# Attention value products: a queue of pending products that crosses units and blocks, and new buffer tags for the transposed weights, compressed scores and block outputs

A Trainium2 kernel in Tile, reviewed for correctness before it was run.

## The reference

~~~python
import jax, jax.numpy as jnp
from jax import lax
import numpy as np
D_MODEL = 1024
BATCH = 1
SEQ = 1024
DEPTH = 2
HEAD_DIM = 64
NSA_HEADS = 8
NSA_KV_HEADS = 2
CMP_LEN = 32
CMP_STRIDE = 16
SEL_LEN = 64
SEL_TOPK = 16
NSA_WINDOW = 512
SWA_HEADS = 8
SWA_KV_HEADS = 2
SWA_WINDOW = 128
Q_BLOCK = 128
MLSTM_HEADS = 4
MLSTM_QK_DIM = 128
MLSTM_V_DIM = 256
MLSTM_CHUNK = 64
CONV_WIDTH = 4
FFN_HIDDEN = -(-8 * D_MODEL // (3 * 256)) * 256
RMS_EPS = 1e-6
NEG_INF = -1e30
FORCE_SCORE = 1e9
NSA_REP = NSA_HEADS // NSA_KV_HEADS
SWA_REP = SWA_HEADS // SWA_KV_HEADS
AB_SPLITS = (NSA_HEADS * HEAD_DIM,) + (NSA_KV_HEADS * HEAD_DIM,) * 6 + (NSA_HEADS * 3, SWA_HEADS * HEAD_DIM, SWA_KV_HEADS * HEAD_DIM, SWA_KV_HEADS * HEAD_DIM)
AB_IN = sum(AB_SPLITS)
AB_MIX = (NSA_HEADS + SWA_HEADS) * HEAD_DIM
C_SPLITS = (2 * MLSTM_HEADS * MLSTM_QK_DIM, MLSTM_HEADS * MLSTM_V_DIM, MLSTM_HEADS * MLSTM_V_DIM, MLSTM_HEADS, MLSTM_HEADS)
C_IN = sum(C_SPLITS)
C_MIX = MLSTM_HEADS * MLSTM_V_DIM
kernel_name = 'nsa_swasink_mlstm_hybrid'
def _split(z, sizes):
    idx = np.cumsum(np.array(sizes))[:-1].tolist()
    return jnp.split(z, idx, axis=-1)
def rmsnorm(x, g):
    xf = x.astype(jnp.float32)
    y = xf * lax.rsqrt(jnp.mean(xf * xf, axis=-1, keepdims=True) + RMS_EPS)
    return (y * g.astype(jnp.float32)).astype(x.dtype)
def swiglu(x, wg, wu, wd):
    return (jax.nn.silu(x @ wg) * (x @ wu)) @ wd
def masked_softmax(logits, mask):
    p = jax.nn.softmax(jnp.where(mask, logits, NEG_INF), axis=-1)
    return jnp.where(mask, p, 0.0)
def selection_map(seq):
    nc = (seq - CMP_LEN) // CMP_STRIDE + 1
    ns = seq // SEL_LEN
    cs = np.arange(nc, dtype=np.int32)[:, None] * CMP_STRIDE
    ss = np.arange(ns, dtype=np.int32)[None, :] * SEL_LEN
    return ((cs < ss + SEL_LEN) & (cs + CMP_LEN > ss)).astype(np.float32)
def compress_kv(kv, pos, w1, w2):
    b, t = kv.shape[:2]
    nc = (t - CMP_LEN) // CMP_STRIDE + 1
    idx = np.arange(nc, dtype=np.int32)[:, None] * CMP_STRIDE + np.arange(CMP_LEN, dtype=np.int32)[None, :]
    blk = kv[:, idx] + pos[None, None, :, None, :]
    blk = blk.transpose(0, 3, 1, 2, 4).reshape(b, kv.shape[2], nc, CMP_LEN * HEAD_DIM)
    return jax.nn.silu(blk @ w1) @ w2
def nsa_attention(q, kc, vc, ksel, vsel, kwin, vwin, gates):
    b, t = q.shape[:2]
    nc = kc.shape[2]
    nb = t // Q_BLOCK
    ns = t // SEL_LEN
    topk = min(SEL_TOPK, ns)
    scale = HEAD_DIM ** -0.5
    sel_map = jnp.asarray(selection_map(t))
    cmp_end = jnp.asarray(np.arange(nc, dtype=np.int32) * CMP_STRIDE + CMP_LEN - 1)
    ksb = ksel.reshape(b, ns, SEL_LEN, NSA_KV_HEADS, HEAD_DIM).transpose(0, 3, 1, 2, 4)
    vsb = vsel.reshape(b, ns, SEL_LEN, NSA_KV_HEADS, HEAD_DIM).transpose(0, 3, 1, 2, 4)
    pad = ((0, 0), (NSA_WINDOW, 0), (0, 0), (0, 0))
    kwp = jnp.pad(kwin, pad)
    vwp = jnp.pad(vwin, pad)
    span = NSA_WINDOW + Q_BLOCK
    gather = jax.vmap(jax.vmap(lambda kb, ix: kb[ix]))
    blocks = jnp.arange(ns, dtype=jnp.int32)
    def block(n):
        start = n * Q_BLOCK
        qb = lax.dynamic_slice_in_dim(q, start, Q_BLOCK, axis=1).transpose(0, 2, 3, 1, 4)
        gb = lax.dynamic_slice_in_dim(gates, start, Q_BLOCK, axis=1).transpose(0, 2, 3, 1, 4)
        tq = start + jnp.arange(Q_BLOCK, dtype=jnp.int32)
        s = jnp.einsum('bgrtd,bgcd->bgrtc', qb, kc).astype(jnp.float32) * scale
        p_c = masked_softmax(s, cmp_end[None, :] <= tq[:, None])
        o_c = jnp.einsum('bgrtc,bgcd->bgrtd', p_c.astype(vc.dtype), vc)
        imp = jnp.einsum('bgrtc,cs->bgts', p_c, sel_map)
        cur = tq // SEL_LEN
        valid = blocks[None, :] * SEL_LEN <= tq[:, None]
        forced = (blocks[None, :] == 0) | (blocks[None, :] == cur[:, None]) | (blocks[None, :] == cur[:, None] - 1)
        score = jnp.where(forced, FORCE_SCORE, jnp.where(valid, imp, NEG_INF))
        top_s, top_i = lax.top_k(score, topk)
        kg = gather(ksb, top_i)
        vg = gather(vsb, top_i)
        kpos = top_i[..., None] * SEL_LEN + jnp.arange(SEL_LEN, dtype=jnp.int32)
        m_s = (top_s > NEG_INF * 0.5)[..., None] & (kpos <= tq[:, None, None])
        m_s = m_s.reshape(b, NSA_KV_HEADS, 1, Q_BLOCK, topk * SEL_LEN)
        s = jnp.einsum('bgrtd,bgtkjd->bgrtkj', qb, kg).astype(jnp.float32) * scale
        p_s = masked_softmax(s.reshape(b, NSA_KV_HEADS, NSA_REP, Q_BLOCK, topk * SEL_LEN), m_s)
        o_s = jnp.einsum('bgrtm,bgtmd->bgrtd', p_s.astype(vg.dtype), vg.reshape(b, NSA_KV_HEADS, Q_BLOCK, topk * SEL_LEN, HEAD_DIM))
        kw = lax.dynamic_slice_in_dim(kwp, start, span, axis=1)
        vw = lax.dynamic_slice_in_dim(vwp, start, span, axis=1)
        sp = start - NSA_WINDOW + jnp.arange(span, dtype=jnp.int32)
        m_w = (sp[None, :] >= 0) & (sp[None, :] <= tq[:, None]) & (tq[:, None] - sp[None, :] < NSA_WINDOW)
        s = jnp.einsum('bgrtd,bsgd->bgrts', qb, kw).astype(jnp.float32) * scale
        p_w = masked_softmax(s, m_w)
        o_w = jnp.einsum('bgrts,bsgd->bgrtd', p_w.astype(vw.dtype), vw)
        o = gb[..., 0:1] * o_c + gb[..., 1:2] * o_s + gb[..., 2:3] * o_w
        return o.transpose(0, 3, 1, 2, 4).reshape(b, Q_BLOCK, NSA_HEADS * HEAD_DIM)
    out = lax.map(block, jnp.arange(nb, dtype=jnp.int32))
    return out.transpose(1, 0, 2, 3).reshape(b, t, NSA_HEADS * HEAD_DIM)
def swa_sink_attention(q, k, v, sinks):
    b, t = q.shape[:2]
    nb = t // Q_BLOCK
    span = SWA_WINDOW + Q_BLOCK
    scale = HEAD_DIM ** -0.5
    pad = ((0, 0), (SWA_WINDOW, 0), (0, 0), (0, 0))
    kp = jnp.pad(k, pad)
    vp = jnp.pad(v, pad)
    sink = sinks.astype(jnp.float32).reshape(1, SWA_KV_HEADS, SWA_REP, 1, 1)
    def block(n):
        start = n * Q_BLOCK
        qb = lax.dynamic_slice_in_dim(q, start, Q_BLOCK, axis=1).transpose(0, 2, 3, 1, 4)
        kb = lax.dynamic_slice_in_dim(kp, start, span, axis=1)
        vb = lax.dynamic_slice_in_dim(vp, start, span, axis=1)
        tq = start + jnp.arange(Q_BLOCK, dtype=jnp.int32)
        sp = start - SWA_WINDOW + jnp.arange(span, dtype=jnp.int32)
        mask = (sp[None, :] >= 0) & (sp[None, :] <= tq[:, None]) & (tq[:, None] - sp[None, :] < SWA_WINDOW)
        logits = jnp.where(mask, jnp.einsum('bgrtd,bsgd->bgrts', qb, kb).astype(jnp.float32) * scale, NEG_INF)
        mx = jnp.maximum(logits.max(axis=-1, keepdims=True), sink)
        e = jnp.exp(logits - mx)
        p = e / (e.sum(axis=-1, keepdims=True) + jnp.exp(sink - mx))
        o = jnp.einsum('bgrts,bsgd->bgrtd', p.astype(vb.dtype), vb)
        return o.transpose(0, 3, 1, 2, 4).reshape(b, Q_BLOCK, SWA_HEADS * HEAD_DIM)
    out = lax.map(block, jnp.arange(nb, dtype=jnp.int32))
    return out.transpose(1, 0, 2, 3).reshape(b, t, SWA_HEADS * HEAD_DIM)
def nsa_swa_mixer(h, w_in, gate_bias, pos_k, pos_v, ck_w1, ck_w2, cv_w1, cv_w2, sinks, w_out):
    b, t, _ = h.shape
    qa, kc, vc, ks, vs, kw, vw, g, qb, kb, vb = _split(h @ w_in, AB_SPLITS)
    kv = lambda a: a.reshape(b, t, NSA_KV_HEADS, HEAD_DIM)
    qa = qa.reshape(b, t, NSA_KV_HEADS, NSA_REP, HEAD_DIM)
    kc = compress_kv(kv(kc), pos_k, ck_w1, ck_w2)
    vc = compress_kv(kv(vc), pos_v, cv_w1, cv_w2)
    gates = jax.nn.sigmoid(g + gate_bias).reshape(b, t, NSA_KV_HEADS, NSA_REP, 3)
    o_a = nsa_attention(qa, kc, vc, kv(ks), kv(vs), kv(kw), kv(vw), gates)
    qb = qb.reshape(b, t, SWA_KV_HEADS, SWA_REP, HEAD_DIM)
    kb = kb.reshape(b, t, SWA_KV_HEADS, HEAD_DIM)
    vb = vb.reshape(b, t, SWA_KV_HEADS, HEAD_DIM)
    o_b = swa_sink_attention(qb, kb, vb, sinks)
    return jnp.concatenate([o_a, o_b], axis=-1) @ w_out
def causal_depthwise_conv(x, w, bias):
    ch = x.shape[-1]
    y = lax.conv_general_dilated(x, w[:, None, :].astype(x.dtype), window_strides=(1,), padding=((CONV_WIDTH - 1, 0),), dimension_numbers=('NWC', 'WIO', 'NWC'), feature_group_count=ch)
    return y + bias
def mlstm_chunkwise(q, k, v, logi, logf):
    b, nh, t, dk = q.shape
    dv = v.shape[-1]
    L = MLSTM_CHUNK
    nc = t // L
    def chunks(a):
        return jnp.moveaxis(a.reshape(a.shape[:2] + (nc, L) + a.shape[3:]), 2, 0)
    causal = jnp.tril(jnp.ones((L, L), dtype=bool))
    def step(carry, inp):
        C, n, m = carry
        qc, kc, vc, ic, fc = inp
        bcum = jnp.cumsum(fc, axis=-1)
        a = bcum + m[..., None]
        D = jnp.where(causal, bcum[..., :, None] - bcum[..., None, :] + ic[..., None, :], -jnp.inf)
        mt = jnp.maximum(a, D.max(axis=-1))
        w_inter = jnp.exp(a - mt)
        S = jnp.einsum('bhtd,bhsd->bhts', qc, kc) * jnp.exp(D - mt[..., None])
        num = w_inter[..., None] * jnp.einsum('bhtd,bhdv->bhtv', qc, C) + jnp.einsum('bhts,bhsv->bhtv', S, vc)
        den = w_inter * jnp.einsum('bhtd,bhd->bht', qc, n) + S.sum(axis=-1)
        hc = num / jnp.maximum(jnp.abs(den), jnp.exp(-mt))[..., None]
        bl = bcum[..., -1]
        wl = bl[..., None] - bcum + ic
        m_new = jnp.maximum(bl + m, wl.max(axis=-1))
        decay = jnp.exp(bl + m - m_new)
        w = jnp.exp(wl - m_new[..., None])
        C_new = decay[..., None, None] * C + jnp.einsum('bhs,bhsd,bhsv->bhdv', w, kc, vc)
        n_new = decay[..., None] * n + jnp.einsum('bhs,bhsd->bhd', w, kc)
        return (C_new, n_new, m_new), hc
    init = (jnp.zeros((b, nh, dk, dv), jnp.float32), jnp.zeros((b, nh, dk), jnp.float32), jnp.zeros((b, nh), jnp.float32))
    _, hs = lax.scan(step, init, (chunks(q), chunks(k), chunks(v), chunks(logi), chunks(logf)))
    return jnp.moveaxis(hs, 0, 2).reshape(b, nh, t, dv)
def mlstm_mixer(h, w_in, conv_w, conv_b, igate_bias, fgate_bias, w_out):
    b, t, _ = h.shape
    qk, v, og, ig, fg = _split(h @ w_in, C_SPLITS)
    qk = jax.nn.silu(causal_depthwise_conv(qk, conv_w, conv_b))
    q, k = jnp.split(qk, 2, axis=-1)
    def heads(a, d):
        return a.reshape(b, t, MLSTM_HEADS, d).transpose(0, 2, 1, 3).astype(jnp.float32)
    q = heads(q, MLSTM_QK_DIM)
    k = heads(k, MLSTM_QK_DIM) * (MLSTM_QK_DIM ** -0.5)
    v = heads(v, MLSTM_V_DIM)
    logi = (ig + igate_bias).astype(jnp.float32).transpose(0, 2, 1)
    logf = jax.nn.log_sigmoid((fg + fgate_bias).astype(jnp.float32)).transpose(0, 2, 1)
    hh = mlstm_chunkwise(q, k, v, logi, logf)
    hh = hh.transpose(0, 2, 1, 3).reshape(b, t, C_MIX).astype(h.dtype) * jax.nn.sigmoid(og)
    return hh @ w_out
def setup_inputs(seed: int = 0) -> dict:
    key = jax.random.key(seed)
    ks = jax.random.split(key, 24)
    ne = (DEPTH + 1) // 2
    no = DEPTH // 2
    def nrm(k, shape, scale):
        return jax.random.normal(k, shape, jnp.float32) * scale
    qk_ch = 2 * MLSTM_HEADS * MLSTM_QK_DIM
    return {
        'x': nrm(ks[0], (BATCH, SEQ, D_MODEL), 1.0),
        'norm_mix': 1.0 + nrm(ks[1], (DEPTH, D_MODEL), 0.02),
        'norm_ffn': 1.0 + nrm(ks[2], (DEPTH, D_MODEL), 0.02),
        'ffn_w_gate': nrm(ks[3], (DEPTH, D_MODEL, FFN_HIDDEN), D_MODEL ** -0.5),
        'ffn_w_up': nrm(ks[4], (DEPTH, D_MODEL, FFN_HIDDEN), D_MODEL ** -0.5),
        'ffn_w_down': nrm(ks[5], (DEPTH, FFN_HIDDEN, D_MODEL), FFN_HIDDEN ** -0.5),
        'ab_w_in': nrm(ks[6], (ne, D_MODEL, AB_IN), D_MODEL ** -0.5),
        'ab_gate_bias': nrm(ks[7], (ne, NSA_HEADS * 3), 0.1),
        'nsa_pos_k': nrm(ks[8], (ne, CMP_LEN, HEAD_DIM), 0.1),
        'nsa_pos_v': nrm(ks[9], (ne, CMP_LEN, HEAD_DIM), 0.1),
        'nsa_cmp_k_w1': nrm(ks[10], (ne, CMP_LEN * HEAD_DIM, HEAD_DIM), (CMP_LEN * HEAD_DIM) ** -0.5),
        'nsa_cmp_k_w2': nrm(ks[11], (ne, HEAD_DIM, HEAD_DIM), HEAD_DIM ** -0.5),
        'nsa_cmp_v_w1': nrm(ks[12], (ne, CMP_LEN * HEAD_DIM, HEAD_DIM), (CMP_LEN * HEAD_DIM) ** -0.5),
        'nsa_cmp_v_w2': nrm(ks[13], (ne, HEAD_DIM, HEAD_DIM), HEAD_DIM ** -0.5),
        'swa_sinks': nrm(ks[14], (ne, SWA_HEADS), 0.5),
        'ab_w_out': nrm(ks[15], (ne, AB_MIX, D_MODEL), AB_MIX ** -0.5),
        'c_w_in': nrm(ks[16], (no, D_MODEL, C_IN), D_MODEL ** -0.5),
        'c_conv_w': nrm(ks[17], (no, CONV_WIDTH, qk_ch), CONV_WIDTH ** -0.5),
        'c_conv_b': nrm(ks[18], (no, qk_ch), 0.02),
        'c_igate_bias': nrm(ks[19], (no, MLSTM_HEADS), 0.1),
        'c_fgate_bias': jnp.linspace(3.0, 6.0, MLSTM_HEADS, dtype=jnp.float32)[None, :] + nrm(ks[20], (no, MLSTM_HEADS), 0.1),
        'c_w_out': nrm(ks[21], (no, C_MIX, D_MODEL), C_MIX ** -0.5),
        'final_norm': 1.0 + nrm(ks[22], (D_MODEL,), 0.02),
    }
def reference(x, norm_mix, norm_ffn, ffn_w_gate, ffn_w_up, ffn_w_down, ab_w_in, ab_gate_bias, nsa_pos_k, nsa_pos_v, nsa_cmp_k_w1, nsa_cmp_k_w2, nsa_cmp_v_w1, nsa_cmp_v_w2, swa_sinks, ab_w_out, c_w_in, c_conv_w, c_conv_b, c_igate_bias, c_fgate_bias, c_w_out, final_norm):
    h = x
    for layer in range(DEPTH):
        j = layer // 2
        hn = rmsnorm(h, norm_mix[layer])
        if layer % 2 == 0:
            h = h + nsa_swa_mixer(hn, ab_w_in[j], ab_gate_bias[j], nsa_pos_k[j], nsa_pos_v[j], nsa_cmp_k_w1[j], nsa_cmp_k_w2[j], nsa_cmp_v_w1[j], nsa_cmp_v_w2[j], swa_sinks[j], ab_w_out[j])
        else:
            h = h + mlstm_mixer(hn, c_w_in[j], c_conv_w[j], c_conv_b[j], c_igate_bias[j], c_fgate_bias[j], c_w_out[j])
        h = h + swiglu(rmsnorm(h, norm_ffn[layer]), ffn_w_gate[layer], ffn_w_up[layer], ffn_w_down[layer])
    return rmsnorm(h, final_norm)
_first_inputs = setup_inputs
def setup_inputs(seed=0):
    import zlib
    import numpy as np
    out = dict(_first_inputs(seed))
    spreads = {}
    factors = {'norm_mix': 7.047,
     'ab_gate_bias': 8.0,
     'nsa_pos_k': 8.0,
     'swa_sinks': 33.658,
     'c_conv_b': 64.0,
     'c_igate_bias': 53.377,
     'final_norm': 7.981,
     'norm_ffn': 8.0,
     'nsa_pos_v': 7.565}
    for name, (base, spread) in spreads.items():
        noise = np.random.default_rng([zlib.crc32(name.encode()), seed]).standard_normal(out[name].shape)
        drawn = base * np.exp(spread * noise) if base else spread * noise
        out[name] = __import__('jax').numpy.asarray(drawn.astype(out[name].dtype))
    for name, factor in factors.items():
        out[name] = (out[name] * factor).astype(out[name].dtype)
    return out
_drawn_inputs = setup_inputs
def setup_inputs(seed=0):
    import zlib
    import numpy as np
    out = dict(_drawn_inputs(seed))
    spreads = {}
    factors = {'c_conv_w': 52.318, 'c_conv_b': 64.0, 'c_igate_bias': 41.099, 'final_norm': 7.987}
    for name, (base, spread) in spreads.items():
        noise = np.random.default_rng([zlib.crc32(name.encode()), seed]).standard_normal(out[name].shape)
        drawn = base * np.exp(spread * noise) if base else spread * noise
        out[name] = __import__('jax').numpy.asarray(drawn.astype(out[name].dtype))
    for name, factor in factors.items():
        out[name] = (out[name] * factor).astype(out[name].dtype)
    return out
~~~

## The kernel before

This version passed the check below.

Parts that the change does not touch are left out, as marked.

~~~python
import numpy as np
import concourse.bass as bass
import concourse.tile as tile
from concourse import mybir
from concourse.masks import make_identity
from itertools import chain
F32 = mybir.dt.float32
F32R = mybir.dt.float32r
AF = mybir.ActivationFunctionType
OP = mybir.AluOpType
AX = mybir.AxisListType
PSUM = bass.MemoryType.PSUM
D, T, P, H5 = 1024, 1024, 128, 512
NC = D // P
FFN = 2816
NEG = -1e30
EPS = 1e-6
ORDER = (3, 2, 1, 0)
PAGES = {"h": 16, "k": 20, "w": 12, "f": 16, "q": 8}
PAGE = 520
EB = 12
OX = ((0, 0), (0, 0), (0, 1), (0, 1))
class Net:
# ... lines 24 to 28 left out
    def page(self, tag, name, dt=F32, w=H5):
        return self.pg.tile([P, PAGE], dt, name=name, tag=tag, bufs=PAGES[tag])[:, :w]
    def pair(self, tag, name):
        return self.page(tag, name, F32R), self.page(tag, name, F32R)
    def resid(self, hf, c):
        if c % 4 == 0:
            self.hq[hf] = self.pg.tile([P, 4, PAGE], F32, name="r", tag="r", bufs=4)
        return self.hq[hf][:, c % 4, :H5]
    def acc(self, name="acc"):
        if self.attn == "sinks":
            return self.ps.tile([P, H5], F32, name=name, tag="pb", bufs=3)
        if self.attn:
            return self.ps.tile([P, H5], F32, name=name, tag="pa", bufs=2)
        return self.ps.tile([P, H5], F32, name=name, tag="acc", bufs=3)
    def tmp_ps(self, name="tp"):
        if self.attn:
            return self.ps.tile([P, H5], F32, name=name, tag="T", bufs=2)
        return self.ps.tile([P, H5], F32, name=name, tag="tp", bufs=3)
    def setup(self, ctx):
        tc, nc = self.tc, self.nc
        self.cst = ctx.enter_context(tc.tile_pool(name="cst", bufs=1))
        self.wp = ctx.enter_context(tc.tile_pool(name="wp", bufs=2))
        self.pg = ctx.enter_context(tc.tile_pool(name="pg", bufs=1))
        self.sm = ctx.enter_context(tc.tile_pool(name="sm", bufs=4))
        self.ps = ctx.enter_context(tc.tile_pool(name="ps", bufs=4, space=PSUM))
        self.dr = ctx.enter_context(tc.tile_pool(name="dr", bufs=1, space=bass.MemoryType.DRAM))
    def consts(self):
        nc, a = self.nc, self.a
        c = self.cst.tile([P, 5 * PAGE], F32, name="consts")
        self.ident, self.ones, self.vec = c[:, 0:P], c[:, P:2 * P], c[:, 2 * P:2 * P + 80]
        self.rms = [c[:, PAGE * (i + 1):PAGE * (i + 1) + H5] for i in range(2)]
        self.small, self.C = c[:, 3 * PAGE:4 * PAGE], c[:, 4 * PAGE:]
        make_identity(nc, self.ident)
        nc.vector.memset(self.ones, 1.0)
        vecs = [("nm", a["norm_mix"], 16), ("nf", a["norm_ffn"], 16), ("fin", a["final_norm"], 8),
                ("cw", a["c_conv_w"], 32), ("cb", a["c_conv_b"], 8)]
        rows = self.wp.tile([80, P], F32, name="vrows", tag="vrows", bufs=1)
# ... lines 66 to 93 left out
    def parts(self, x, tag, eng, to=None):
        hi, lo = to or self.pair(tag, "hi")
        self.hi_copy(hi, x, eng)
        self.lo_sub(lo, x, hi)
# ... lines 98 to 108 left out
    def raw_w(self):
        t = self.wp.tile([P, 4 * PAGE], F32, name="ws", tag="ws")
        return t[:, :2048].rearrange("p (k n) -> p k n", k=8)
    def both_w(self):
        t = self.wp.tile([P, 4 * PAGE], F32R, name="whl", tag="whl")
        return t[:, :2048].rearrange("p (i k n) -> p i k n", i=2, k=8)
    def small_w(self):
        t = self.wp.tile([P, 2 * PAGE], F32R, name="wh", tag="wh", bufs=4)
# ... lines 117 to 130 left out
    def product(self, ps, w, xs, start=True, stop=True):
        nc = self.nc
        n = len(xs)
        for k, (xh, xl) in enumerate(xs):
            nc.tensor.matmul(ps, w[:, 0, k], xh, start=(start and k == 0), stop=False)
            nc.tensor.matmul(ps, w[:, 0, k], xl, start=False, stop=False)
            nc.tensor.matmul(ps, w[:, 1, k], xh, start=False, stop=(stop and k == n - 1))
    def product_steps(self, ps, w, xs):
        for k in range(0, len(xs), 2):
            for i in (k, k + 1):
                xh, xl = xs[i]
                self.nc.tensor.matmul(ps, w[:, 0, i], xh, start=i == 0, stop=False)
                self.nc.tensor.matmul(ps, w[:, 0, i], xl, start=False, stop=False)
                self.nc.tensor.matmul(ps, w[:, 1, i], xh, start=False, stop=i == len(xs) - 1)
            if k + 2 < len(xs):
                yield
    def load_narrow(self, cols, width):
        nc = self.nc
# ... lines 149 to 200 left out
    def rb(self, hf):
        if self.rbs[hf] is None:
            nc = self.nc
            p = self.acc("nrm") if self.attn else self.ps.tile([P, H5], F32, name="nrm", tag="ts", bufs=3)
# ... lines 205 to 239 left out
    def begin(self):
        nc, xt = self.nc, self.xt
        self.hs = self.dr.tile([22, P, T], F32, name="hs")
        self.spill = self.dr.tile([NC, P, T], F32, name="spill")
        self.sd = self.dr.tile([11, P, 4, H5], F32, name="sd")
        self.xs = [[None] * NC for _ in range(2)]
        self.rbs = []
        for hf in range(2):
            ss = self.sm.tile([P, 4, 2], F32, name="ss", bufs=1)
# ... lines 249 to 259 left out
            r = self.sm.tile([P, 2, 4], F32, name="r1", bufs=1)
# ... lines 261 to 268 left out
            nc.scalar.copy(rb, p)
            self.rbs.append(rb)
    def attn_consts(self):
        nc, a = self.nc, self.a
        misc = self.misc = self.at.tile([P, 4 * PAGE], F32, name="misc")
        self.misc2 = self.small[:, 0:131]
        self.kvc = self.at.tile([P, 2 * PAGE], F32R, name="kvc")[:, :3 * P]
# ... lines 276 to 291 left out
    def xpair(self, key):
        t = self.xq.pop(key, None)
        if t is None:
            t = self.xq[key] = self.pg.tile([P, 4, PAGE], F32R, name="x", tag="oh" if key == "oh" else "x",
# ... lines 296 to 298 left out
    def oxpair(self, hf, i):
        if i == 0:
            self.oq[hf] = self.pg.tile([P, 4, PAGE], F32R, name="ox", tag="ox", bufs=6)
        return self.oq[hf][:, 2 * i, :H5], self.oq[hf][:, 2 * i + 1, :H5]
    def four(self):
        t = self.pg.tile([P, 4, PAGE], F32, name="m", tag="m", bufs=4)
        return [t[:, i, :H5] for i in range(4)]
    def kv_page(self, br, g, i):
        if (br, g) not in self.kv:
            self.kv[br, g] = self.pg.tile([P, 4, PAGE], F32R, name="kv", tag="kv", bufs=6)
# ... lines 309 to 329 left out
    def ab_in(self):
# ... lines 331 to 333 left out
        self.qs = self.dr.tile([2, 2, H5, T], F32, name="qs")
        self.kvs = {}
        QA, KC, VC, KS, VS, KW, VW, G, QB, KB, VB = (0, 512, 640, 768, 896, 1024, 1152, 1280, 1304, 1816, 1944)
        def q_tile(kind, mt):
            def f(ps, hf):
# ... lines 339 to 341 left out
                for i, t in enumerate((qh, ql)):
                    nc.sync.dma_start(self.qs[kind, i, mt * P:(mt + 1) * P, hf * H5:(hf + 1) * H5], t.bitcast(F32))
            return f
        def k_tile(br):
# ... lines 346 to 356 left out
        def c_tile(kv):
            def f(ps, hf):
                if hf == 0:
                    self.kvs[kv] = self.at.tile([P, 1040], F32, name="kvs", bufs=1)
# ... lines 361 to 368 left out
        def g_part():
            w = self.load_narrow([(w_in[:, G:G + 24], 0)], 32)
            for hf in range(2):
# ... lines 372 to 379 left out
                nc.vector.tensor_scalar(self.ig[:, hf * 4:hf * 4 + 4].rearrange("p a b -> p (a b)"), p[:, :96],
                                        1.0, None, op0=OP.add)
                yield
        def part(c0, fs):
            ws = self.w_first if c0 == KB else self.load_w(w_in[:, c0:c0 + 256], NC)
            order = [(0, 0), (1, 0), (0, 1), (1, 1)] if c0 == KB else [(0, 0), (0, 1), (1, 0), (1, 1)]
            sw = {}
            for i, hf in order:
                if i not in sw:
                    sw[i] = self.split_w(ws[i])
                ps = self.acc()
                yield from self.product_steps(ps, sw[i], self.xs[hf])
                fs[i](ps, hf)
                yield
        first = [(KB, [k_tile(2), v_tile(2)]), (QB, [q_tile(1, 0), q_tile(1, 1)])]
        second = [(QB + 256, [q_tile(1, 2), q_tile(1, 3)]), (KC, [c_tile(0), c_tile(1)]),
                  (KS, [k_tile(0), v_tile(0)]), (KW, [k_tile(1), v_tile(1)]), (QA, [q_tile(0, 0), q_tile(0, 1)])]
        third = [(QA + 256, [q_tile(0, 2), q_tile(0, 3)])]
        first, second, third = [[part(*x) for x in xs] for xs in (first, second, third)]
        return chain(first[0], g_part(), first[1]), chain(*second), chain(*third)
    def log_sigmoid(self, out, z):
        nc = self.nc
# ... lines 402 to 407 left out
    def compress(self, kv):
# ... lines 409 to 429 left out
        nc.scalar.activation(s, ps[:64, :P], AF.Silu, bias=bias)
        po = self.tmp_ps()
        if kv == 0:
            nc.tensor.matmul(po[:64, :P], w2, s, start=True, stop=True)
        for g in range(2):
            if kv == 0:
                c = slice(64 * g, 64 * g + nb)
                k = self.kvc[:, 64 * g:64 * g + 64]
                nc.vector.memset(k.bitcast(F32), 0.0)
                nc.scalar.copy(k[0:64, :nb], po[:64, c])
                nc.vector.tensor_tensor(k[64:128, :nb], po[:64, c], k[0:64, :nb].bitcast(F32), op=OP.subtract)
                self.Kc[g] = k
            else:
                c = slice(64 * g, 64 * g + 64)
                nc.tensor.matmul(po[:nb, c], s[:, 64 * g:64 * g + nb], w2, start=True, stop=True)
                vt = self.kvc[:, P + P * g:2 * P + P * g]
                nc.vector.memset(vt.bitcast(F32), 0.0)
                nc.scalar.copy(vt[:nb, 0:64], po[:nb, c])
                nc.vector.tensor_tensor(vt[:nb, 64:128], po[:nb, c], vt[:nb, 0:64].bitcast(F32), op=OP.subtract)
                self.Vc[g] = vt
    def load_q(self, kind, g, n):
        nc = self.nc
        q = self.pg.tile([P, 2, PAGE], F32R, name="qa", tag="qa", bufs=4)
        qa, qb = q[:, 0, :H5], q[:, 1, :H5]
        for i, t in enumerate((qa, qb)):
            src = self.qs[kind, i, 256 * g:256 * g + 256, n * P:(n + 1) * P].rearrange("(r d) q -> d r q", d=64)
            for k in range(2):
                self.last_q = nc.sync.dma_start(t[64 * k:64 * k + 64].bitcast(F32).rearrange("d (r q) -> d r q", r=4), src)
        return qa, qb
    def key_parts(self, br, g, lo, hi):
        out, at = [], 0
        while lo <= hi:
            hf = lo // 4
            e = min(hi, hf * 4 + 3)
            out.append((self.K[br, g, hf][:, (lo % 4) * P:(e % 4 + 1) * P], at))
            at += (e - lo + 1) * P
            lo = e + 1
        return out
    def units(self, kind, g, n):
        def vals(br, first):
            return [self.V[br, g, j // 4][:, (j % 4) * P:(j % 4 + 1) * P] for j in range(first, n + 1)]
        mks, mkw = (m.rearrange("p a b -> p (a b)") for m in (self.mks, self.mkw))
        if kind == 0:
            first = max(0, n - 4)
            w, ww = (n + 1) * P, (n + 1 - first) * P
            return [(0, [(self.Kc[g], 0)], 64, self.mkc[:, 56 - 8 * n:120 - 8 * n], [self.Vc[g]]),
                    (1, self.key_parts(0, g, 0, n), w, mks[:, 1024 - w:], vals(0, 0)),
                    (2, self.key_parts(1, g, first, n), ww, mkw if n >= 4 else mks[:, 1024 - ww:], vals(1, first))]
        first = max(0, n - 1)
        w = (n + 1 - first) * P
        return [(3, self.key_parts(2, g, first, n), w, self.mkw[:, 0:5:4] if n else self.mkw[:, 4], vals(2, first))]
    def pinned(self, ins):
        return self.tc.keep_in_program_order(ins)
    def scores(self, q, unit, g, n):
        nc = self.nc
        br, parts, w, mask, _ = unit
        qa, qb = q
        st = self.sm.tile([P, 4, 4], F32, name="st", bufs=6)
        es = []
        two = br < 3 and n >= 4
        def tile():
            if two:
                return self.ps.tile([P, 2 * H5], F32, name="S", bufs=2)
            return self.ps.tile([P, H5], F32, name="S1", bufs=3)
        def products(p, at, r):
            for k, c in parts:
                for i, qq in enumerate((qa, qb)):
                    nc.tensor.matmul(p[:, at + c:at + c + k.shape[1]], qq[:, r * P:(r + 1) * P], k,
                                     start=i == 0, stop=i == 1, skip_group_check=True)
        nm, l = st[:, 0], st[:, 1]
        if br == 0:
            p = tile()
            for r in range(4):
                products(p, 64 * r, r)
            yield st, es
            s = p[:, :256].rearrange("p (r k) -> p r k", r=4)
            nc.vector.tensor_tensor(s, s, mask[:, None, :].to_broadcast([P, 4, 64]), op=OP.add)
            nc.vector.tensor_reduce(nm, s, AX.X, OP.max, negate=True)
            if n == 0:
                nc.vector.tensor_scalar(nm, nm, 1e20, None, op0=OP.min)
            ec = self.page("w", "ec", w=256).rearrange("p (r k) -> p r k", r=4)
            for r in range(4):
                nc.scalar.activation(ec[:, r], s[:, r], AF.Exp, bias=nm[:, r:r + 1], accum_out=l[:, r:r + 1])
                es.append(ec[:, r])
            yield st, es
            return
        at = max(0, n - 4) * P if br == 2 and two else 0
        per = 2 if w <= 256 else 1
        ss = []
        for r in range(4):
            if r % per == 0:
                p = tile()
            c = at + r % per * 256
            products(p, c, r)
            s = p[:, c:c + w]
            sv = s.rearrange("p (a b) -> p a b", a=mask.shape[1]) if len(mask.shape) == 3 else s
            nc.vector.tensor_tensor_reduce(sv, sv, mask, -1.0, 1e20, OP.add, OP.min, nm[:, r:r + 1])
            ss.append(s)
            if br < 3:
                if g == 0 and n < 4:
                    if r % per == 0:
                        e2 = self.page("k", "e")
                    e = e2[:, r % per * 256:r % per * 256 + w]
                else:
                    e = self.pg.tile([P, 2 * PAGE], F32, name="e", tag="e", bufs=EB)[:, :w]
                nc.scalar.activation(e, s, AF.Exp, bias=nm[:, r:r + 1], scale=-1.0, accum_out=l[:, r:r + 1])
                es.append(e)
            yield st, es
        if br == 3:
            nc.vector.tensor_tensor(nm, nm, self.sink[:, 1, 4 * g:4 * g + 4], op=OP.min)
            for r in range(4):
                if r % 2 == 0:
                    e2 = self.page("w", "e3")
                e = e2[:, r % 2 * 256:r % 2 * 256 + w]
                nc.scalar.activation(e, ss[r], AF.Exp, bias=nm[:, r:r + 1], scale=-1.0, accum_out=l[:, r:r + 1])
                es.append(e)
            yield st, es
    def weights(self, unit, g, n, st, es):
        nc = self.nc
        br, _, w, _, _ = unit
        nm, l, t, f = (st[:, i] for i in range(4))
        if br == 3:
            nc.vector.tensor_tensor(t, nm, self.sink[:, 0, 4 * g:4 * g + 4], op=OP.add)
            nc.scalar.activation(t, t, AF.Exp)
            nc.vector.tensor_tensor(t, t, l, op=OP.add)
        else:
            ig = self.ig[:, n, g * 12:(g + 1) * 12].rearrange("p (r b) -> p b r", b=3)[:, br]
            if n == 0:
                nc.vector.scalar_tensor_tensor(t, l, 0.5, ig, op0=OP.max, op1=OP.mult)
            else:
                nc.vector.tensor_tensor(t, l, ig, op=OP.mult)
        nc.vector.reciprocal(f, t)
        for r in range(4):
            self.last_scale = nc.gpsimd.tensor_scalar(es[r][:, :w], es[r][:, :w], f[:, r:r + 1], 0.0, op0=OP.mult, op1=OP.add)
    def values(self, unit, es, po, first, last):
        nc = self.nc
        br, _, w, _, vals = unit
        n = min(P, w)
        late = None
        def products(j, v, eh, el):
            self.pinned(nc.tensor.matmul(po, v[:n], eh[:n], start=first and j == 0, stop=False))
            self.pinned(nc.tensor.matmul(po, v[:n], el[:n], start=False, stop=last and j == len(vals) - 1))
        for j, v in enumerate(vals):
            tp = self.tmp_ps("T")
            for r in range(4):
                t = nc.tensor.transpose(tp[:n, r * P:(r + 1) * P], es[r][:, j * P:j * P + n], self.ident)
                if r == 0:
                    self.pinned(t)
            eh, el = self.pair("k", "eh")
            nc.scalar.copy(eh[:n], tp[:n])
            nc.vector.tensor_tensor(el[:n], tp[:n], eh[:n].bitcast(F32), op=OP.subtract)
            if late:
                products(*late)
            late = j, v, eh, el
            yield
        yield lambda: products(*late)
    def outputs(self, kind, g, n, po):
        nc = self.nc
        t = self.page("w", "ot")
        o = self.page("w", "o", F32R)
        nc.scalar.copy(o[0:64], po[0:64])
        nc.vector.tensor_tensor(t[64:128], po[0:64], o[0:64].bitcast(F32), op=OP.subtract)
        nc.vector.tensor_tensor(o[64:128], po[64:128], t[64:128], op=OP.add)
        r0 = (kind * 8 + 4 * g) * 64
        for i in range(2):
            nc.sync.dma_start(self.os[i, r0:r0 + 256, n * P:(n + 1) * P].rearrange("(r d) q -> d r q", d=64),
                              o[64 * i:64 * i + 64].bitcast(F32).rearrange("d (r q) -> d r q", r=4))
    def blocks(self, todo):
        work, pos = [], []
        for i, b in enumerate(todo):
            sizes = [1, b[2] + 1, min(b[2], 4) + 1] if b[0] == 0 else [min(b[2], 1) + 1]
            for k, size in enumerate(sizes):
                work.append((b, k, k == len(sizes) - 1))
                pos.append((i + sum(sizes[:k]) / sum(sizes), size / sum(sizes)))
        pos += [(len(todo) + i, 1) for i in range(2)]
        qs, done, late = {}, [], None
        def ahead(i):
            if i < len(todo):
                qs[todo[i]] = self.load_q(*todo[i])
        ahead(0)
        ahead(1)
        for i in range(len(work) + 2):
            tiles, sc = iter(()), iter(())
            per = 1
            if i > 1:
                b, k, last = work[i - 2]
                unit = done[i - 2][2]
                if k == 0:
                    po = self.acc("po")
                tiles = self.values(unit, done[i - 2][1], po, k == 0, last)
                per = -(-len(unit[4]) // 4)
            if i < len(work):
                b, j, _ = work[i]
                if j == 0:
                    ahead(todo.index(b) + 2)
                    us = self.units(*b)
                sc = self.scores(qs[b], us[j], b[1], b[2])
            if 0 < i <= len(work):
                st, es, u = done[i - 1]
                self.weights(u, work[i - 1][0][1], work[i - 1][0][2], st, es)
            res, end = None, None
            self.attn = "sinks" if pos[i][0] < 24 else "nsa"
            for r in range(5):
                res = next(sc, res)
                if r == 0 and late:
                    late()
                    late = None
                for k in range(per):
                    x = next(tiles, None)
                    if callable(x):
                        end = x
                    yield pos[i][0] + pos[i][1] * (r * per + k + 1) / (5 * per)
            for x in tiles:
                if callable(x):
                    end = x
            for res in sc:
                pass
            if i < len(work):
                done.append((*res, us[j]))
            if end:
                def late(end=end, args=work[i - 2][0], po=po, last=work[i - 2][2]):
                    end()
                    if last:
                        self.outputs(*args, po)
        late()
    def mixer_ab(self):
        nc, tc = self.nc, self.tc
        self.Kc, self.Vc = {}, {}
        self.attn = "sinks"
        with tc.tile_pool(name="at", bufs=1) as self.at:
            self.attn_consts()
            self.os = self.dr.tile([2, 1024, T], F32, name="os")
            first, second, third = self.ab_in()
            for _ in first:
                pass
            self.h = [[None] * NC for _ in range(2)]
            todo = [(1, g, n) for g in range(2) for n in range(8)]
            todo += [(0, 0, n) for n in range(4)] + [(0, 1, n) for n in range(4)]
            todo += [(0, g, n) for n in range(4, 8) for g in range(2)]
            def squares(steps):
                for done in steps:
                    if done:
                        if done[0] == 0:
                            self.norm_begin()
                            self.norm_end()
                        self.square(self.h[0][done[0]], 0)
                    yield
                self.rb(0)
                yield
            def parts():
                for c in range(NC):
                    with self.tc.issue_after(self.last_scale.ins):
                        self.norm_parts(self.h[0][c], 0, c, "nf", 0)
                    yield
            beside = [(0.0, 0.0, 13.6, 80, second), (14.0, 14.0, 17.8, 16, third),
                      (18.0, 18.6, 26.4, 32, self.ab_out(range(4, 8), (0, 1))),
                      (26.9, 27.8, 31.0, 17, squares(self.ab_out(range(0, 4), (0,)))),
                      (31.8, 32.4, 33.9, 9, self.ab_out(range(0, 2), (1,))), (32.4, 32.4, 33.9, 8, parts())]
            done = [0] * len(beside)
            for at in self.blocks(todo):
                for i, (load, start, end, steps, gen) in enumerate(beside):
                    want = max(steps * (at - start) / (end - start), at >= load)
                    while done[i] < want and next(gen, self) is not self:
                        done[i] += 1
            for _ in chain(*(x[4] for x in beside)):
                pass
            self.attn = False
            last = self.ab_out(range(2, 4), (1,))
            next(last)
            head = self.ffn_head(0)
            next(head)
            self.B = {}
            for step in last:
                if step:
                    self.square(self.h[1][step[0]], 1)
# ... lines 705 to 707 left out
            self.scaled(0, 1)
            next(head)
            self.scaled(0, 0)
    def ab_out(self, chunks, hfs):
        nc = self.nc
        w_out = self.a["ab_w_out"][0]
        c0, n = chunks[0], len(chunks)
        xs = {hf: [] for hf in hfs}
        for hf in hfs:
            for c in chunks:
                t = self.xpair("oh")
                with self.behind():
                    for i in range(2):
                        nc.sync.dma_start(t[i].bitcast(F32), self.os[i, c * P:(c + 1) * P, hf * H5:(hf + 1) * H5])
                xs[hf].append(t)
        yield
        for c2 in range(4):
            ws = self.load_w(w_out[P * c0:P * (c0 + n), c2 * 256:(c2 + 1) * 256], n)
            for i in range(2):
                c = c2 * 2 + i
                w = self.split_w(ws[i])
                for hf in hfs:
# ... lines 730 to 734 left out
                    ps = self.acc()
                    yield from self.product_steps(ps, w, xs[hf])
                    nc.vector.tensor_add(h, h, ps)
                    yield c, hf
    def behind(self):
        return self.tc.issue_after(self.last_q.ins)
# ... lines 741 to 763 left out
    def gated(self, wg, wu, hf, m):
        nc = self.nc
        pg = self.acc("pg")
        self.product(pg, wg, self.xs[hf])
        self.rb(hf)
        pu = self.acc("pu")
        self.product(pu, wu, self.xs[hf])
        g = self.page("w", "g")
        self.times_r(g, pg, hf)
        self.silu = nc.scalar.activation(g, g, AF.Silu)
        u = self.page("w", "u")
# ... lines 775 to 777 left out
    def ffn_head(self, layer):
        for i in range(2):
            w = [self.split_w(self.load_w(self.a[f"ffn_w_{n}"][layer][:, i * P:(i + 1) * P], NC, P)[0]) for n in ("gate", "up")]
            self.gated(*w, 0, i)
            yield
    def operand(self, name, j, x):
        if j % 2 == 0:
            t = self.pg.tile([P, 4, PAGE], F32R, name="y", tag="y", bufs=16)
# ... lines 786 to 816 left out
    def half_parts(self, w):
# ... lines 818 to 820 left out
        return t
    def half_products(self, ps, w, x, first=True, last=True, t=None):
        nc = self.nc
        if t is None:
            t = self.half_parts(w)
        for k, (xh, xl) in enumerate(x):
            nc.tensor.matmul(ps, t[:, 0, k], xh, start=first and k == 0, stop=False, skip_group_check=True)
            nc.tensor.matmul(ps, t[:, 0, k], xl, start=False, stop=False, skip_group_check=True)
            nc.tensor.matmul(ps, t[:, 1, k], xh, start=False, stop=last and k == 3, skip_group_check=True)
    def wino(self, st, out, between=None):
        nc = self.nc
        a11, a12, a21, a22 = (st[:, 4 * k:4 * k + 4, P * m:P * m + P] for m in range(2) for k in range(2))
        def pair():
            t = self.pg.tile([P, 2, PAGE], F32, name="s", tag="s", bufs=3)
# ... lines 835 to 837 left out
        def bank():
            return self.ps.tile([P, H5], F32, name="wb", bufs=6)
        def prod(ps, w, n, first=True, t=None):
            self.half_products(ps, w, self.B[n], first, t=t)
        t = [None] * 4
        if between:
            t[0] = self.half_parts(a11)
        s1, s2 = pair()
        combine(s1, a21, a22, OP.add)
        combine(s2, s1, a11, OP.subtract)
# ... lines 848 to 860 left out
        out(0, 0, a, c11)
        s3, s4 = pair()
        combine(s3, a11, a21, OP.subtract)
        prod(b, s3, "T3", False)
# ... lines 865 to 888 left out
    def gated_rest(self, wg, wu):
        nc = self.nc
        sts = [self.load_raw(w) for w in (wg, wu)]
        for i in range(2):
            p = []
            for st in sts:
                p.append(self.acc("pr"))
                for k in range(2):
                    self.half_products(p[-1], st[:, 4 * k:4 * k + 4, P * i:P * i + P], self.B[f"B{k + 1}2"], k == 0, k == 1)
# ... lines 898 to 901 left out
    def park(self, hf):
        for c in range(NC):
            self.nc.sync.dma_start(self.spill[c][:, hf * H5:(hf + 1) * H5], self.h[hf][c])
    def ffn(self, layer, last, head=False):
        nc, a = self.nc, self.a
        wg, wu, wd = (a[f"ffn_w_{n}"][layer] for n in ("gate", "up", "down"))
        if not head:
            if last:
                self.park_tokens()
            else:
# ... lines 912 to 914 left out
            steps = self.ffn_head(layer)
            next(steps)
            self.scaled(layer, 1)
            next(steps)
            self.scaled(layer, 0)
        self.gated_rest(wg[:, :2 * P], wu[:, :2 * P])
        for m in range(2, 22, 2):
            self.gated2(wg[:, m * P:(m + 2) * P], wu[:, m * P:(m + 2) * P], m, self.sums if m == 2 else None)
            for k in (m // 2 - 1, 10)[:1 + (m == 18)]:
                self.weight_sums(wd, k)
        if last:
            with self.tc.issue_after(self.silu.ins):
                nc.scalar.preload_act_table_set("natural_log_exp_and_others")
        else:
            self.norm_begin()
        self.down(wd, layer, last)
        self.norm_end()
    def park_tokens(self):
        nc = self.nc
        self.tokens = self.dr.tile([T, D], F32, name="tokens")
# ... lines 935 to 943 left out
    def weight_sums(self, wd, k):
# ... lines 945 to 948 left out
        t = self.pg.tile([P, 4, PAGE], F32, name="m", tag="m", bufs=4)
# ... lines 950 to 955 left out
    def down_block(self, k, hf):
        out = []
        for i in range(0, 11, 4):
            n = min(4, 11 - i)
            t = self.pg.tile([P, 4, PAGE], F32, name="hb", tag="hb", bufs=12)
            nc = self.nc
            with self.tc.issue_after(self.first_up.ins):
                self.last_hb = nc.sync.dma_start(t[:, :n, :H5], self.hs[11 * k + i:11 * k + i + n, :, hf * H5:(hf + 1) * H5]
                                                 .rearrange("k p t -> p k t"))
            out.append(t)
        return out
    def down_product(self, ps, a, b, last, first, end):
        nc = self.nc
        xo, wo = {}, {}
        def mm(i, k):
            s = slice(i * P, i * P + P)
            (xh, xl), (wh, wl) = xo[k], wo[k]
            if last:
                parts = (xh[:, s], wh), (xl[:, s], wh), (xh[:, s], wl)
            else:
                parts = (wh[:, s], xh), (wh[:, s], xl), (wl[:, s], xh)
            for q, (l, r) in enumerate(parts):
                nc.tensor.matmul(ps[i], l, r, start=first and k == 0 and q == 0, stop=end and k == 10 and q == 2,
                                 skip_group_check=True)
        for k in range(0, 11, 2):
# ... lines 981 to 985 left out
            for src, to, tag, eng in ((b(k, n), xo, "xo", "act"), (st[:, k % 4:k % 4 + n], wo, "wo", "pool")):
                t = self.pg.tile([P, 4, PAGE], F32R, name=tag, tag=tag, bufs=3)
# ... lines 988 to 996 left out
        for i in range(4):
            for k in range(8, 11):
                mm(i, k)
            yield i
    def down(self, wd, layer, last):
        nc = self.nc
        add, sub = nc.vector.tensor_add, nc.vector.tensor_sub
        def rows(k, m):
            return lambda i, n: wd[k * 1408 + i * P:k * 1408 + (i + n) * P, m * H5:(m + 1) * H5].rearrange("(k p) d -> p k d", p=P)
        def sums(i):
            return lambda k, n: self.sd[k:k + n, :, i].rearrange("k p d -> p k d")
        def raw(b):
            return lambda k, n: b[k // 4][:, k % 4:k % 4 + n, :H5]
        def diff(out, x, y):
            def f(k, n):
# ... lines 1012 to 1015 left out
        def bank():
            return [self.ps.tile([P, H5], F32, name="dn", bufs=8) for _ in range(4)]
        if last:
            f = self.a["final_norm"]
            fin = self.rms
            ss = self.sm.tile([P, 8, 4], F32, name="fs", bufs=1)
        h = {}
        def residual(m, hf):
            with self.tc.issue_after(self.last_dn.ins):
                if last:
                    t = self.pg.tile([P, 4, PAGE], F32, name="ht", tag="ht", bufs=4)
                    src = self.tokens[hf * H5:(hf + 1) * H5, m * H5:(m + 1) * H5].rearrange("(i p) d -> p i d", p=P)
                else:
                    t = self.pg.tile([P, 4, PAGE], F32, name="r", tag="r", bufs=4)
# ... lines 1030 to 1032 left out
            return h[m, hf]
        def done(m, hf, i):
            x = h[m, hf][i]
            if last:
                n = hf * 4 + i
                nc.scalar.activation(self.page("w", "sqf"), x, AF.Square, accum_out=ss[:, n, m:m + 1])
# ... lines 1039 to 1046 left out
        b11 = self.down_block(0, 0)
        for i in self.down_product(a, rows(0, 0), raw(b11), last, True, True):
            nc.scalar.copy(u3[i], a[i])
        c = bank()
        b12 = self.down_block(0, 1)
        for i in self.down_product(c, sums(0), diff(b11, b12, b11), last, True, True):
            pass
        b21 = self.down_block(1, 0)
        h11 = residual(0, 0)
        for i in self.down_product(a, rows(1, 0), raw(b21), last, False, True):
            add(h11[i], h11[i], a[i])
            done(0, 0, i)
        b22 = self.down_block(1, 1)
        u2 = self.four()
        b = bank()
        for i in self.down_product(b, sums(1), diff(b11, b22, b11), last, True, True):
            add(u2[i], u3[i], b[i])
        if last:
            with self.tc.issue_after(self.last_dn.ins):
                for i in range(2):
                    nc.sync.dma_start(fin[i], bass.AP(tensor=f.tensor, offset=f.offset + i * H5, ap=[[0, P], [1, H5]]))
        h22 = residual(1, 1)
        for i in range(4):
            add(h22[i], h22[i], c[i])
        for i in self.down_product(b, sums(2), diff(b12, b22, b12), last, False, True):
            add(u3[i], u3[i], b[i])
            add(h22[i], h22[i], u3[i])
            done(1, 1, i)
        h12, h21 = residual(0, 1), residual(1, 0)
        for i in range(4):
            add(h12[i], h12[i], u2[i])
        for i in self.down_product(c, sums(3), raw(b22), last, False, True):
            add(h12[i], h12[i], c[i])
            done(0, 1, i)
        for i in range(4):
            add(h21[i], h21[i], u3[i])
        d = bank()
        for i in self.down_product(d, rows(1, 1), diff(b21, b11, b21), last, True, True):
            sub(h21[i], h21[i], d[i])
            done(1, 0, i)
    def final(self, n, h, ss, fin):
        nc = self.nc
# ... lines 1089 to 1097 left out
    def mixer_c(self):
        with self.tc.tile_pool(name="ml", bufs=1) as self.ml:
            self.c_body()
        self.mix_out(self.a["c_w_out"][0], 1, self.ox)
    def c_gates(self):
# ... lines 1103 to 1105 left out
        ml = lambda shape, name: self.ml.tile(shape, F32, name=name)
# ... lines 1107 to 1171 left out
        self.Md = self.dr.tile([32, P], F32, name="Md")
# ... lines 1173 to 1194 left out
    def c_in(self, h):
# ... lines 1196 to 1201 left out
        for i in range(2):
# ... lines 1203 to 1205 left out
            for hf in range(2):
# ... lines 1207 to 1213 left out
                if i == 0 and hf == 0:
                    qk = self.pg.tile([P, 4, PAGE], F32, name="qk", tag="qk", bufs=2)
# ... lines 1216 to 1227 left out
        va4 = self.pg.tile([P, 4, PAGE], F32, name="va", tag="va", bufs=2)
# ... lines 1229 to 1248 left out
    def c_rec(self, h):
        nc = self.nc
        C = self.C[:, h % 2 * 258:h % 2 * 258 + 257]
        for hf in range(2):
            rec = self.pg.tile([P, 4, PAGE], F32, name="rec", tag="rec", bufs=2)
# ... lines 1254 to 1276 left out
            for j in range(4):
# ... lines 1278 to 1283 left out
                pn = self.ps.tile([P, H5], F32, name="pn", tag="ts", bufs=3)[:, :257]
                nc.tensor.matmul(pn, e[:, s], va, start=True, stop=True)
                if n:
                    pi = self.ps.tile([P, H5], F32, name="pi", tag="ts", bufs=3)[:, :257]
# ... lines 1288 to 1299 left out
                den = self.sm.tile([P, 2], F32, name="den")
# ... lines 1301 to 1307 left out
            for i in range(2):
# ... lines 1309 to 1311 left out
                if i == 0 and hf == 0:
                    o4 = self.pg.tile([P, 4, PAGE], F32, name="o", tag="o", bufs=3)
                o = self.o[2 * h + i, hf] = o4[:, 2 * i + hf, :H5]
                nc.scalar.copy(o, p)
    def c_og(self, h):
        nc = self.nc
        ws = self.load_w(self.a["c_w_in"][0][:, 2048 + h * 256:2048 + (h + 1) * 256], NC)
        for i in range(2):
            w = self.split_w(ws[i])
            c = 2 * h + i
            for hf in range(2):
                ps = self.acc()
                self.product(ps, w, self.xs[hf])
                if i == 0 and hf == 0:
                    og4 = self.pg.tile([P, 4, PAGE], F32, name="og", tag="og", bufs=1)
# ... lines 1327 to 1343 left out
_INS = ["x", "norm_mix", "norm_ffn", "ffn_w_gate", "ffn_w_up", "ffn_w_down", "ab_w_in", "ab_gate_bias", "nsa_pos_k",
        "nsa_pos_v", "nsa_cmp_k_w1", "nsa_cmp_k_w2", "nsa_cmp_v_w1", "nsa_cmp_v_w2", "swa_sinks", "ab_w_out", "c_w_in",
        "c_conv_w", "c_conv_b", "c_igate_bias", "c_fgate_bias", "c_w_out", "final_norm"]
def kernel(**inputs):
# ... lines 1348 to 1351 left out
    for name in _INS:
        x = np.ascontiguousarray(inputs[name])
        arrays[f"in_{name}"] = x
        args[name] = nc.dram_tensor(f"in_{name}", x.shape, mybir.dt.from_np(x.dtype), kind="ExternalInput").ap()
    out = nc.dram_tensor("out", (1, T, D), F32, kind="ExternalOutput").ap()
# ... lines 1357 to 1361 left out
~~~

## The change

The value stage of the attention pipeline used to hold one pair of products back behind its transposes and flushed it at each unit boundary. The change keeps one `pending` list across units and blocks, so each product is issued two transposed tiles later and TensorE need not wait for the copies that split a tile into high and low parts. A block's output step is passed in as `after` and runs with that block's last product. The high/low pairs and output pages move to their own six-slot tag `eh`, and the compressed-branch weights join tag `e`, which relieves tags `k` and `w`.

~~~diff
--- before.py
+++ after.py
@@ -506,9 +506,9 @@
             nc.vector.tensor_tensor(s, s, mask[:, None, :].to_broadcast([P, 4, 64]), op=OP.add)
             nc.vector.tensor_reduce(nm, s, AX.X, OP.max, negate=True)
             if n == 0:
                 nc.vector.tensor_scalar(nm, nm, 1e20, None, op0=OP.min)
-            ec = self.page("w", "ec", w=256).rearrange("p (r k) -> p r k", r=4)
+            ec = self.pg.tile([P, 2 * PAGE], F32, name="ec", tag="e", bufs=EB)[:, :256].rearrange("p (r k) -> p r k", r=4)
             for r in range(4):
                 nc.scalar.activation(ec[:, r], s[:, r], AF.Exp, bias=nm[:, r:r + 1], accum_out=l[:, r:r + 1])
                 es.append(ec[:, r])
             yield st, es
@@ -560,34 +560,35 @@
                 nc.vector.tensor_tensor(t, l, ig, op=OP.mult)
         nc.vector.reciprocal(f, t)
         for r in range(4):
             self.last_scale = nc.gpsimd.tensor_scalar(es[r][:, :w], es[r][:, :w], f[:, r:r + 1], 0.0, op0=OP.mult, op1=OP.add)
-    def values(self, unit, es, po, first, last):
+    def values(self, unit, es, po, first, last, pending, after):
         nc = self.nc
         br, _, w, _, vals = unit
         n = min(P, w)
-        late = None
         def products(j, v, eh, el):
             self.pinned(nc.tensor.matmul(po, v[:n], eh[:n], start=first and j == 0, stop=False))
             self.pinned(nc.tensor.matmul(po, v[:n], el[:n], start=False, stop=last and j == len(vals) - 1))
+            if last and j == len(vals) - 1:
+                after()
         for j, v in enumerate(vals):
             tp = self.tmp_ps("T")
             for r in range(4):
                 t = nc.tensor.transpose(tp[:n, r * P:(r + 1) * P], es[r][:, j * P:j * P + n], self.ident)
                 if r == 0:
                     self.pinned(t)
-            eh, el = self.pair("k", "eh")
+            t = self.pg.tile([P, 2, PAGE], F32R, name="eh", tag="eh", bufs=6)
+            eh, el = t[:, 0, :H5], t[:, 1, :H5]
             nc.scalar.copy(eh[:n], tp[:n])
             nc.vector.tensor_tensor(el[:n], tp[:n], eh[:n].bitcast(F32), op=OP.subtract)
-            if late:
-                products(*late)
-            late = j, v, eh, el
+            pending.append(lambda j=j, v=v, eh=eh, el=el: products(j, v, eh, el))
+            if len(pending) > 2:
+                pending.pop(0)()
             yield
-        yield lambda: products(*late)
     def outputs(self, kind, g, n, po):
         nc = self.nc
-        t = self.page("w", "ot")
-        o = self.page("w", "o", F32R)
+        t = self.pg.tile([P, 2, PAGE], F32R, name="ot", tag="eh", bufs=6)
+        o, t = t[:, 0, :H5], t[:, 1, :H5].bitcast(F32)
         nc.scalar.copy(o[0:64], po[0:64])
         nc.vector.tensor_tensor(t[64:128], po[0:64], o[0:64].bitcast(F32), op=OP.subtract)
         nc.vector.tensor_tensor(o[64:128], po[64:128], t[64:128], op=OP.add)
         r0 = (kind * 8 + 4 * g) * 64
@@ -601,9 +602,9 @@
             for k, size in enumerate(sizes):
                 work.append((b, k, k == len(sizes) - 1))
                 pos.append((i + sum(sizes[:k]) / sum(sizes), size / sum(sizes)))
         pos += [(len(todo) + i, 1) for i in range(2)]
-        qs, done, late = {}, [], None
+        qs, done, pending = {}, [], []
         def ahead(i):
             if i < len(todo):
                 qs[todo[i]] = self.load_q(*todo[i])
         ahead(0)
@@ -615,9 +616,9 @@
                 b, k, last = work[i - 2]
                 unit = done[i - 2][2]
                 if k == 0:
                     po = self.acc("po")
-                tiles = self.values(unit, done[i - 2][1], po, k == 0, last)
+                tiles = self.values(unit, done[i - 2][1], po, k == 0, last, pending, lambda b=b, po=po: self.outputs(*b, po))
                 per = -(-len(unit[4]) // 4)
             if i < len(work):
                 b, j, _ = work[i]
                 if j == 0:
@@ -626,33 +627,23 @@
                 sc = self.scores(qs[b], us[j], b[1], b[2])
             if 0 < i <= len(work):
                 st, es, u = done[i - 1]
                 self.weights(u, work[i - 1][0][1], work[i - 1][0][2], st, es)
-            res, end = None, None
+            res = None
             self.attn = "sinks" if pos[i][0] < 24 else "nsa"
             for r in range(5):
                 res = next(sc, res)
-                if r == 0 and late:
-                    late()
-                    late = None
                 for k in range(per):
-                    x = next(tiles, None)
-                    if callable(x):
-                        end = x
+                    next(tiles, None)
                     yield pos[i][0] + pos[i][1] * (r * per + k + 1) / (5 * per)
-            for x in tiles:
-                if callable(x):
-                    end = x
+            for _ in tiles:
+                pass
             for res in sc:
                 pass
             if i < len(work):
                 done.append((*res, us[j]))
-            if end:
-                def late(end=end, args=work[i - 2][0], po=po, last=work[i - 2][2]):
-                    end()
-                    if last:
-                        self.outputs(*args, po)
-        late()
+        for late in pending:
+            late()
     def mixer_ab(self):
         nc, tc = self.nc, self.tc
         self.Kc, self.Vc = {}, {}
         self.attn = "sinks"
~~~

## The check

The check is the build for the chip, then a run in the instruction-level simulator with its race detector on. The run must end, and the outputs must be finite and agree with the reference within bounds. The ways it can end:

A. it passes
B. a data race: two accesses to the same memory (SBUF, PSUM or DRAM) that nothing orders, a PSUM bank conflict among them
C. a semaphore race: a wait that different increments can meet, or an increment or clear that is not ordered with a wait and can change what the wait sees
D. deadlock or hang: instructions wait on each other for ever, whether the build finds the cycle, the simulator stops, or the run times out
E. NaN or inf turns up in an output or on the way
F. wrong values: finite, but they differ from the reference by more than the check allows
G. a read of memory that was never written or still holds another tile's data, or an access out of bounds
H. the build refuses the kernel: no space, an operand or instruction that the hardware rules do not allow, or a check of the builder such as low-precision accumulation
I. the chip stops the program with an error

## The review, before the run

**Closures.** Each queued lambda binds `j, v, eh, el` as defaults, and `products` closes over its own generator's `po, first, last, n`. `after` binds `b` and `po` as defaults. Products leave first in, first out, so one block's accumulation ends before the next block's `start=True`. The final `for late in pending` loop drains the rest. Safe.

**`eh`, 6 slots.** At most three pairs wait when a pop happens, plus output tiles still in their store. A reused slot waits only on earlier products or an earlier store. No cycle found.

**`T`, 2 slots.** The pinned order is transpose j, then product j-2. Transpose j needs the copies of j-2, which need an `eh` slot freed by much older products. Safe.

**`e`, 12 slots.** Three consecutive units of an n>=4 block now hold 1+4+4 = 9 tiles. Safe by count.

**Space.** `eh` adds 6 × 4160 = 24,960 bytes per partition, while `k` loses its pairs. `ec` also starts tag `e` at block 16, earlier than before. The full SBUF budget is not visible, so some risk remains.

**PSUM at block 24.** `po` of block 23 (`pb`) outlives the first block-24 scores, which use the two-bank tag `S`. Its last product is pinned behind block-24 transposes. One lingering bank leaves room for `S`, so this should only delay, with a small deadlock risk.

**Shapes and dtypes.** The `ec` view, the `o`/`t` views and the `n=64` rows of the compressed unit match the old ones. Accumulation order is unchanged.

**DRAM tile `os`: least trust.** `outputs` writes it and `ab_out` reads it. The order comes from the order in which the code emits the two. `ab_out` is released by fixed positions in `beside`, which the change leaves alone, while `outputs` now comes later.

- Load at 18.0 (sinks rows): block 15's last product pops while `work[19]` is scored, near 17.07. Safe.
- Load at 26.9 (`hf` 0, n<4): block 23's output is emitted near 25.0. Safe.
- Load at 31.8, `ab_out(range(0, 2), (1,))`: it reads rows 0–255, tokens 512–1023. It therefore needs block 30, `(0, 0, 7)`, which writes tokens 896–1023 of those rows.

The third case in numbers, for n=7. The sizes are [1, 8, 5], so block 31's units start at 31.0, 31.071 and 31.643.

Block 30's last unit has five tiles, and its values run while (31, unit 1) is scored. In the old code `late()` then ran at `r == 0` of the next trip. `outputs` came at 31.643, before 31.8.

In the new code two products, j=3 and j=4, remain pending. The next trip handles (31, unit 0), which has one value tile, so it pops only j=3. That trip yields at 31.714, 31.786, 31.857, 31.929 and 32.0.

At 31.857 the test `at >= load` becomes true and the first step of `ab_out` emits its loads from `self.os[i, c * P:(c + 1) * P, hf * H5:(hf + 1) * H5]`. Product j=4, and with it `outputs` of block 30, is popped only on the next trip, just before the yield at 32.1.

The load therefore precedes the store in program order. The dependency recorded is a write after a read, so the store waits for the load, and no race is reported. `behind()` orders the load only after `last_q`.

Rows 0–255, columns 896–1023, of both planes of `os` have never been written at that point. The simulator holds NaN there. If the run let that load through, the matmuls would put NaN into `h[1]` for the last 128 tokens in every channel chunk, and it would spread through the norm and later layers to the output.

The cause is a read of never-written DRAM. It most likely surfaces as NaN, though the simulator could name it as an unwritten read.

A 4%, B 2%, C 1%, D 8%, E 47%, F 5%, G 29%, H 3%, I 1%

Forecast: E

## The result

The version produced NaN or inf.

~~~text
NonfiniteError: os_375 has 16384 nan elements, 25%
~~~

## The repair

A later version passed the same check. Against the failing version:

~~~diff
--- before.py
+++ after.py
@@ -669,19 +669,19 @@
                 yield
             def parts():
                 for c in range(NC):
                     with self.tc.issue_after(self.last_scale.ins):
                         self.norm_parts(self.h[0][c], 0, c, "nf", 0)
                     yield
             beside = [(0.0, 0.0, 13.6, 80, second), (14.0, 14.0, 17.8, 16, third),
                       (18.0, 18.6, 26.4, 32, self.ab_out(range(4, 8), (0, 1))),
                       (26.9, 27.8, 31.0, 17, squares(self.ab_out(range(0, 4), (0,)))),
-                      (31.8, 32.4, 33.9, 9, self.ab_out(range(0, 2), (1,))), (32.4, 32.4, 33.9, 8, parts())]
+                      (32.3, 32.4, 33.9, 9, self.ab_out(range(0, 2), (1,))), (32.4, 32.4, 33.9, 8, parts())]
             done = [0] * len(beside)
             for at in self.blocks(todo):
                 for i, (load, start, end, steps, gen) in enumerate(beside):
                     want = max(steps * (at - start) / (end - start), at >= load)
                     while done[i] < want and next(gen, self) is not self:
                         done[i] += 1
             for _ in chain(*(x[4] for x in beside)):
                 pass
             self.attn = False
~~~

## Why

The fault is an order of emission. `outputs` stores a block's result into the DRAM tile `os`, and `ab_out` loads it back. Which comes first is decided by the position at which each is emitted. The change moved `outputs` later and left the load positions in `beside` as they were.

**What the late load needs.** The entry `(31.8, 32.4, 33.9, 9, self.ab_out(range(0, 2), (1,)))` reads chunks 0 and 1 of each plane, which are rows 0–255, at tokens 512–1023. `todo` holds 16 sink blocks, then 8 blocks with n<4, then (0,0,4), (0,1,4) and so on. Block 30 is therefore `(0, 0, 7)`. Its `r0` is 0, so it stores rows 0–255 at tokens 896–1023, and no other block stores there.

**Before the change.** Block 31 has sizes [1, 8, 5], so its units start at 31, 31.071 and 31.643. Block 30's last unit is evaluated beside (31, unit 1). Its flush and its `outputs` then ran at `r == 0` of the next trip, before that trip's first yield at 31.714. The first yield at or past 31.8 is 31.857, so the store was emitted first.

**After the change.**
- Block 30's last unit has five tiles, and `if len(pending) > 2:` leaves j=3 and j=4 queued.
- The trip for (31, unit 2) evaluates (31, unit 0), which has one tile. It pops only j=3.
- That trip yields at 31.714, 31.786, 31.857, 31.929 and 32.0. At 31.857 `at >= load` holds, and the first step of `ab_out` emits its loads.
- Product j=4 calls `after()`, and so `outputs`. It is popped at the first tile of the next trip, before the yield at 32.1.

The load comes first in program order, so the later store can only be ordered behind it. No race arises, but the load meets bytes that nothing has written, and the simulator fills those with NaN.

**The message.** One load covers 128 rows × 512 tokens = 65,536 elements. Block 30's missing part of it is 128 × 128 = 16,384, which is 25%. The text is "os_375 has 16384 nan elements, 25%", so the count matches exactly.

**The repair.** It changes one number, 31.8 to 32.3. The load can now be emitted no earlier than 32.3, after block 30's store was emitted before 32.1, so it becomes an ordinary read after a write. This is a cure, not a silenced check, because the load now receives the attention output. It does not tie the load to the store, so another shift in `outputs` could reopen the gap. The arithmetic allows 32.1 as well (not run).

The move of `ec` to tag `e`, the `eh` tiles, the bound lambdas and the dropped `late` machinery all stand in the passing version. None of them is a fault by itself. The delay from the queue matters only through the unchanged position.

**Not settled.** Four loads (two chunks, two planes) miss the same share, and the message does not say which one was caught. What the shorter lead before the products, which are paced from 32.4, costs in time is not shown.

## On a chip

On a chip nothing shown here would raise an error: the load would bring in whatever those DRAM bytes last held, and the output projection for the last 128 tokens would use it in place of the NSA result of heads 0–3. This rests on the code's emission order; what unwritten DRAM holds on a chip is shown nowhere, so NaN itself is not assured there.

## The review in hindsight

The review found the fault and chose the right letter. The deciding step was to take each `ab_out` entry of `beside` and ask which block it needs and when that block's `outputs` is now emitted. For block 30 it counted that a one-tile unit "pops only j=3", and so set the load at 31.857 against the store just before 32.1.

It followed the NaN through `h[1]` and later layers to the output. That inference was not tested, because the tool stopped at `os` itself. The part of its missing region that falls in one load, 128 rows by 128 columns, is 25% of that load, which could have been worked out before any run.

The figure "near 17.07" for block 15 is slightly off. `work[19]` is unit 0 of block 17, whose sizes are [1, 2, 2], so its first yield is at 17.04 and the pop comes before it. The conclusion that this load is safe stands.

## What to carry to other kernels

When work is deferred through a queue, find every consumer whose place was tuned to the old timing and count the new emission point of each producer against it. A queue drained by later arrivals delays most where the next unit is short: here a one-tile unit popped one product and left the last behind. If a read is emitted before the write it needs, dependency tracking orders the write after the read, so the read still gets unwritten or stale data and no race need be reported.
